# A change to a kernel

A Trainium2 kernel in raw Bass. Each change is traced through the code before it is run; then its result is given, and at the end why.

## The inputs

From the reference program:

~~~python
D_MODEL = 1024
BATCH = 1
SEQ = 512
DEPTH = 2
N_META = 16
Q_BLOCK = 128
GROUP_HEAD_DIM = 64
D_MIX = D_MODEL
ATTN_HEADS = 8
ATTN_HEAD_DIM = 64
D_ATTN = ATTN_HEADS * ATTN_HEAD_DIM
D_CONV = D_MIX // 4
D_SC = D_MIX - D_ATTN - D_CONV
CONV_KERNEL = 31
SC_KERNEL = 3
D_FF = 2816
FFN_KERNEL = 3
RMS_EPS = 1e-6
LN_EPS = 1e-5
IN_SPLITS = (D_ATTN, D_ATTN, D_ATTN, ATTN_HEADS,
             D_CONV, D_CONV,
             D_SC, D_SC, D_SC)
D_IN = sum(IN_SPLITS)
NEG_INF = -1e30
HEAD_DIM = 64
N_HEADS = D_MODEL // HEAD_DIM
N_MIXERS = 4
GROUP_HEADS = N_HEADS // N_MIXERS
GROUP_WIDTH = GROUP_HEADS * HEAD_DIM
D_FF_2 = 4 * D_MODEL
NORM_EPS = 1e-6
NEG_INF_2 = -1e30
FORCE = 1e30
TINY = 1e-30
N_BUCKETS = 32
MAX_DISTANCE = 128
N_BIAS_HEADS = 3 * GROUP_HEADS
MOBA_BLOCK = 256
MOBA_TOPK = 3
MOBA_Q_CHUNK = 64
NSA_KV_DIM = HEAD_DIM
CMP_LEN = 32
CMP_STRIDE = 16
CMP_HIDDEN = 256
SLC_LEN = 64
SLC_TOPN = 4
WINDOW = 512
DIFF_HALF = HEAD_DIM // 2
D_IN_2 = sum(SPLIT_SIZES)
def setup_inputs(seed=0):
    out = dict(first_inputs(seed))
    for name, value in second_inputs(seed + 1).items():
        if name != "x":
            out[name + "_2"] = value
    return out
def setup_inputs(seed=0):
    import zlib
    import numpy as np
    out = dict(_drawn_inputs(seed))
    spreads = {}
    factors = {'a_ln_b': 3.727,
     'norm_attn_2': 2.803,
     'cmp_pos_k_2': 8.0,
     'cmp_pos_v_2': 6.96,
     'cmp_k_w1_2': 3.24,
     'cmp_k_w2_2': 3.237,
     'diff_lambda_2': 8.0,
     'diff_subln_2': 4.67}
    for name, (base, spread) in spreads.items():
        noise = np.random.default_rng([zlib.crc32(name.encode()), seed]).standard_normal(out[name].shape)
        drawn = base * np.exp(spread * noise) if base else spread * noise
        out[name] = jnp.asarray(drawn.astype(out[name].dtype))
    for name, factor in factors.items():
        out[name] = (out[name] * factor).astype(out[name].dtype)
    return out
~~~

## The kernel

This version passes the check below. Parts that the changes do not touch are left out, as marked.

~~~python
from contextlib import ExitStack, nullcontext
import numpy as np
import concourse.bass as bass
from concourse import mybir
F32 = mybir.dt.float32
F32R = mybir.dt.float32r
ALU = mybir.AluOpType
ACT = mybir.ActivationFunctionType
AX_X = mybir.AxisListType.X
P = 128
D = 1024
KD = D // P
DEPTH = 2
# ... lines 14 to 16 left out
NEG = 1e30
DH = 64
# ... lines 19 to 25 left out
TB = SEQ
HEADS_B = 4
FF2 = 4096
N_CMP = 31
CMP_LEN, CMP_STRIDE, CMP_HID = 32, 16, 256
N_BUCKETS = 32
N_SLC, SLC_LEN, SLC_TOP = 8, 64, 4
# ... lines 33 to 35 left out
SLOT = 16 * UNIT
class Signal:
    def __init__(self, sem, per_layer, step=1):
        self.sem, self.per_layer, self.step = sem, per_layer, step
    def at(self, layer, n):
        return layer * (self.per_layer * self.step) + n * self.step
def pass_waits(eng, S):
    eng.sem_inc(S["passed"], 1)
# ... lines 44 to 53 left out
        self.nc, self.ctx = nc, ctx
    def sb(self, name, shape, dtype=F32):
        return self.ctx.enter_context(self.nc.sbuf_tensor(name, shape, dtype))
# ... lines 57 to 60 left out
    count, src = source
# ... lines 62 to 91 left out
    for c, (b_hi, _) in enumerate(b):
        mm = nc.tensor.matmul(out[c], a_lo, b_hi, start=False, stop=stop)
# ... lines 94 to 103 left out
def norm_stage(nc, S, layer, use, T, x, gain, out, residual=None, plain=False):
    ps, sq, rstd = S["psum"], S["scratch"], S["rstd"]
# ... lines 106 to 109 left out
        def _(act):
            for k in range(KD):
                nc.scalar.activation(sq[:, k, 0:T], x[:, k, 0:T], ACT.Square).then_inc(S["squared"].sem, 1)
            act.wait_ge(S["summed"].sem, S["summed"].at(layer, use + 1))
            nc.scalar.activation(split(rstd[:, 0:T], T), banks(ps, 0, T), ACT.Ln,
                                 bias=S["eps6"][:, 0:1]).then_inc(S["rooted"].sem, 1)
            act.wait_ge(S["rooted"].sem, S["rooted"].at(layer, use + 1))
            nc.scalar.activation(rstd[:, 0:T], rstd[:, 0:T], ACT.Exp, scale=-0.5).then_inc(S["rstd_ready"].sem, 1)
            if in_parts:
                for k in range(KD):
                    act.wait_ge(S["scaled"].sem, S["scaled"].at(layer, KD * use + k + 1))
                    nc.scalar.activation(out[0][:, k, 0:T], sq[:, k, 0:T], ACT.Copy).then_inc(S["rounded"].sem, 1)
        @block.tensor
        def _(pe):
            for k in range(KD):
                pe.wait_ge(S["squared"].sem, S["squared"].at(layer, KD * use + k + 1))
                for c, (c0, cn) in enumerate(chunks(T)):
                    last = nc.tensor.matmul(ps[:, c, 0:cn], S["mean_mat"][:, :], sq[:, k, c0:c0 + cn],
                                            start=(k == 0), stop=(k == KD - 1))
            last.then_inc(S["summed"].sem, 1)
        @block.vector
        def _(dve):
            dve.wait_ge(S["rstd_ready"].sem, S["rstd_ready"].at(layer, use + 1))
            for k in range(KD + 2):
                if k < KD:
                    nc.vector.scalar_tensor_tensor(out=value[:, k, 0:T], in0=x[:, k, 0:T], scalar=gain[:, k:k + 1],
                                                   in1=rstd[:, 0:T], op0=ALU.mult,
                                                   op1=ALU.mult).then_inc(S["scaled"].sem, 1)
                if k >= 2 and residual is not None:
                    dve.wait_ge(S["scaled"].sem, S["scaled"].at(layer, KD * use + k - 1))
                    nc.vector.tensor_tensor(residual[:, k - 2, 0:T], residual[:, k - 2, 0:T], out[:, k - 2, 0:T], ALU.add)
                elif k >= 2 and in_parts:
                    dve.wait_ge(S["rounded"].sem, S["rounded"].at(layer, KD * S["split_norm"][use] + k - 1))
                    nc.vector.tensor_tensor(out[1][:, k - 2, 0:T], sq[:, k - 2, 0:T],
                                            out[0][:, k - 2, 0:T].bitcast(F32), ALU.subtract)
def linear_stage(nc, S, W, layer, T, weights, slots, x, base, mm_base, part_base, free_base, then,
                 units=KD, tile_parts=1, evacuate="copy", out=None, out_parts=None):
    ps, mm_done, free, w_lo = S["psum"], W["mm_done"], S["psum_free"], W["w_lo"]
# ... lines 148 to 156 left out
        def _(sp):
            ring_feed(sp, W, layer, base, w_lo, lambda j: j * per_slot + (part_base + per_slot),
                      (slots, weights), then)
        @block.tensor
        def _(pe):
            with pe.Fori(0, rounds) as it:
                for j in range(4):
                    b, first, last = j // tile_parts, j % tile_parts == 0, (j + 1) % tile_parts == 0
                    if first:
                        pe.wait_ge(free.sem, free.at(layer, it * bufs + (free_base + b + 1)))
                    pe.wait_ge(w_lo.sem, w_lo.at(layer, it * 4 + (part_base + j + 1)))
                    for k in range(units):
                        kx, cols = (j % tile_parts) * units + k, slice(k * UNIT, (k + 1) * UNIT)
                        mm = product(nc, [ps[:, wide * b + c, 0:cn] for c, (_, cn) in enumerate(chunks(T))],
                                     (W["hi"][:, j % 2, cols], W["lo"][:, j % 2, cols]),
                                     [(x_hi[:, kx, c0:c0 + cn], x_lo[:, kx, c0:c0 + cn]) for c0, cn in chunks(T)],
                                     first and k == 0, last and k == units - 1)
                    mm.then_inc(mm_done.sem, 1)
# ... lines 175 to 237 left out
def fox_stage(nc, S, layer, M):
    ps, ident = S["psum"], S["ident"]
# ... lines 240 to 248 left out
        M[x] for x in ("meta_q", "meta_n", "meta_top", "meta_sum", "meta_p", "meta_pt"))
    scored, maxed, joined, split_top, turned, rows_out = (
        S[x] for x in ("fx_scored", "fx_maxed", "fx_joined", "fx_split_top", "fx_turned", "fx_rows_out"))
    score_t, probs, mixed, copied, logged, inverted, scaled = (
        S[x] for x in ("fx_score_t", "fx_probs", "fx_mixed", "fx_copied", "fx_logged", "fx_inverted", "fx_scaled"))
# ... lines 254 to 269 left out
    with nc.Block() as block:
        @block.tensor
        def _(pe):
            def score(pair, u):
# ... lines 274 to 286 left out
                for h in range(2):
                    rows = slice(DH * h, DH * (h + 1))
# ... lines 289 to 295 left out
            def transposed(pair, jj):
# ... lines 297 to 314 left out
                for h in range(2):
                    rows = slice(DH * h, DH * (h + 1))
# ... lines 317 to 375 left out
        def _(act):
# ... lines 377 to 386 left out
            def log_sums(pair):
# ... lines 388 to 390 left out
                for h in range(2):
                    rows, other = slice(DH * h, DH * (h + 1)), slice(DH * (1 - h), DH * (2 - h))
# ... lines 393 to 416 left out
        def _(dve):
# ... lines 418 to 450 left out
            def copy_mixed(pair):
                dve.wait_ge(mixed.sem, mixed.at(layer, K * (pair + 1)))
                for h in range(2):
                    rows = slice(DH * h, DH * (h + 1))
# ... lines 455 to 460 left out
            for pair in range(PAIRS):
# ... lines 462 to 466 left out
                else:
# ... lines 468 to 480 left out
                    for h in range(2):
                        rows = slice(DH * h, DH * (h + 1))
# ... lines 483 to 486 left out
        def _(pool):
# ... lines 488 to 491 left out
            pass_waits(pool, S)
            for part, w in enumerate((qk_hi, qk_lo)):
                for h in range(2):
                    rows = slice(DH * h, DH * (h + 1))
# ... lines 496 to 499 left out
            pass_waits(pool, S)
            for pair in range(PAIRS):
                pool.wait_ge(copied.sem, copied.at(layer, pair + 1))
# ... lines 503 to 519 left out
def in_stage_a(nc, S, W, layer, A, M):
    ps, mm_done, w_lo = S["psum"], W["mm_done"], W["w_lo"]
# ... lines 522 to 541 left out
    with nc.Block() as block:
        @block.sync
        def _(sp):
            full = W["full"]
            for j in range(12):
                sp.wait_ge(w_lo.sem, w_lo.at(layer, 2 * j + 2 if j < 5 else QK + 2 * (j - 5)))
                src = A["win"][layer, j + 2] if j < 10 else A["wout"][layer, j - 10]
                sp.dma_start(W["tiles"][:, j % 2, :], src).then_inc(full[j % 2], 16)
        @block.tensor
        def _(pe):
# ... lines 552 to 568 left out
            pass_waits(pe, S)
# ... lines 570 to 611 left out
        def _(act):
# ... lines 613 to 656 left out
            for half in range(2):
                nc.scalar.activation(f_rows[64 * half:64 * half + HEADS_A, :], fx[:, :], ACT.Copy).then_inc(f_step.sem, 1)
# ... lines 659 to 771 left out
def head_norm_stage(nc, S, layer, M):
    ps, y, sq = S["psum"], M["y"], S["scratch"]
# ... lines 774 to 776 left out
        S[x] for x in ("hn_sq", "hn_pe", "hn_ln", "hn_root", "hn_dve", "hn_high"))
    with nc.Block() as block:
        @block.tensor
        def _(pe):
            for k in range(KD):
                pe.wait_ge(hn_sq.sem, hn_sq.at(layer, k + 1))
                if k >= 4:
                    pe.wait_ge(hn_ln.sem, hn_ln.at(layer, k - 3))
                for c, (c0, cn) in enumerate(chunks(TA)):
                    mm = nc.tensor.matmul(ps[:, 2 * (k % 4) + c, 0:cn], S["mean64"][:, :], sq[:, k, c0:c0 + cn],
                                          start=True, stop=True)
                mm.then_inc(hn_pe.sem, 1)
        @block.scalar
        def _(act):
            for k in range(KD):
                nc.scalar.activation(sq[:, k, :], y[:, k, :], ACT.Square).then_inc(hn_sq.sem, 1)
            for k in range(KD):
                act.wait_ge(hn_pe.sem, hn_pe.at(layer, k + 1))
                nc.scalar.activation(split(sq[:, k, :], TA), banks(ps, 2 * (k % 4), TA), ACT.Ln,
                                     bias=S["eps6"][:, 0:1]).then_inc(hn_ln.sem, 1)
            for k in range(KD + 2):
                if k < KD:
                    act.wait_ge(hn_ln.sem, hn_ln.at(layer, k + 1))
                    nc.scalar.activation(sq[:, k, :], sq[:, k, :], ACT.Exp, scale=-0.5).then_inc(hn_root.sem, 1)
                if k >= 2:
                    act.wait_ge(hn_dve.sem, hn_dve.at(layer, k - 1))
                    nc.scalar.activation(u_hi[:, k - 2, :], y[:, k - 2, :], ACT.Copy).then_inc(hn_high.sem, 1)
        @block.vector
        def _(dve):
            for k in range(KD + 2):
                if k < KD:
                    dve.wait_ge(hn_root.sem, hn_root.at(layer, k + 1))
                    nc.vector.scalar_tensor_tensor(out=y[:, k, :], in0=y[:, k, :], scalar=g[:, k:k + 1],
                                                   in1=sq[:, k, :], op0=ALU.mult,
                                                   op1=ALU.mult).then_inc(hn_dve.sem, 1)
                if k >= 2:
                    dve.wait_ge(hn_high.sem, hn_high.at(layer, k - 1))
                    nc.vector.tensor_tensor(u_lo[:, k - 2, :], y[:, k - 2, :], u_hi[:, k - 2, :].bitcast(F32),
                                            ALU.subtract)
def up_stage_a(nc, S, W, layer, A, M, hid):
    ps, mm_done, w_lo = S["psum"], W["mm_done"], W["w_lo"]
    u_hi, u_lo = M["u"]
    free, convolved, activated, gated = S["psum_free"], S["ff_conv"], S["ff_act"], S["ff_gated"]
    multiplied, high_out = S["ff_mult"], S["ff_high"]
# ... lines 821 to 824 left out
    with nc.Block() as block:
        @block.sync
        def _(sp):
            ring_feed(sp, W, layer, base, w_lo, lambda j: j * 2 + (part_base + 2),
                      (FF_PAIRS, lambda j: A["wup"][layer, j]), lambda j: A["wdown"][layer, j])
        @block.tensor
        def _(pe):
            with pe.Fori(0, rounds) as it:
                for j in range(4):
                    pe.wait_ge(free.sem, free.at(layer, it * 4 + (free_base + j + 1)))
                    pe.wait_ge(w_lo.sem, w_lo.at(layer, it * 4 + (part_base + j + 1)))
                    for k in range(KD):
                        cols = slice(k * UNIT, (k + 1) * UNIT)
                        mm = product(nc, [ps[:, 2 * j + c, 0:cn] for c, (_, cn) in enumerate(chunks(TA))],
                                     (W["hi"][:, j % 2, cols], W["lo"][:, j % 2, cols]),
                                     [(u_hi[:, k, c0:c0 + cn], u_lo[:, k, c0:c0 + cn]) for c0, cn in chunks(TA)],
                                     k == 0, k == KD - 1)
                    mm.then_inc(mm_done.sem, 1)
        @block.scalar
        def _(act):
# ... lines 845 to 847 left out
            def step(it, last):
                for j in range(4):
# ... lines 850 to 853 left out
                    nc.scalar.activation(split(z_pad[:, j, TAPS_SHORT - 1:TAPS_SHORT - 1 + TA], TA),
                                         banks(ps, 2 * j, TA), ACT.Copy).then_inc(free.sem, 1)
                    if j % 2 == 1:
                        act.wait_ge(convolved.sem, convolved.at(layer, it * 4 + (4 + j)))
                        nc.scalar.activation(cv[:, j - 1, :], cv[:, j - 1, :], ACT.Silu).then_inc(activated.sem, 1)
                        act.wait_ge(multiplied.sem, multiplied.at(layer, it * 2 + (j // 2 + 1)))
                        nc.scalar.activation(hid[0][:, it * 2 + j // 2, :], cv[:, j, :], ACT.Copy).then_inc(high_out.sem, 1)
# ... lines 861 to 866 left out
        def _(dve):
            def low(it, j):
                weight_low(nc, dve, W, layer, j % 2, (j // 2) % 2, (j % 2) * LOT, LOT, it * 4 + (part_base + j + 1))
            def step(it, last):
                for j in range(4):
# ... lines 872 to 885 left out
                    if j % 2 == 1:
                        dve.wait_ge(activated.sem, activated.at(layer, m + 1))
                        dve.wait_ge(convolved.sem, convolved.at(layer, it * 4 + (4 + j + 1)))
                        nc.vector.tensor_tensor(cv[:, j, :], cv[:, j - 1, :], cv[:, j, :],
                                                ALU.mult).then_inc(multiplied.sem, 1)
# ... lines 891 to 897 left out
def first_stack(nc, G, A, h):
    with ExitStack() as ctx:
        sb = Scope(nc, ctx).sb
        def sem(name):
            return ctx.enter_context(nc.semaphore(name))
        def signal(name, per_layer, step=1):
            return Signal(sem(name), per_layer, step)
# ... lines 905 to 914 left out
        M = {"col": col, "steps": STEPS_A, "strip": strip, "strip_meta": strip_meta, "fixed": fixed}
        ring = {"tiles": G["ring"], "full": [sem(f"slot{s}_full_a") for s in range(2)],
                "mm_done": signal("mm_done_a", MM_A), "per_layer": SLOTS_A,
                "w_hi": signal("w_hi_a", LOTS_A), "w_lo": signal("w_lo_a", LOTS_A)}
        S = dict(G["consts"])
        S.update(
            psum=G["psum"], rstd=rstd, ones=ones, split_norm={0: 0, 2: 1},
# ... lines 922 to 934 left out
        for name in ("hn_sq", "hn_pe", "hn_ln", "hn_root", "hn_dve", "hn_high"):
            S[name] = signal(name, KD)
        for name, per in (("scored", 20), ("maxed", 20), ("joined", 4), ("split_top", 8), ("turned", 4), ("rows_out", 4),
                          ("score_t", 20), ("probs", 20), ("mixed", 20), ("copied", 4), ("logged", 8), ("inverted", 4),
                          ("scaled", 4)):
            S["fx_" + name] = signal("fx_" + name, per)
        consts_in, masks_in = sem("consts_in_a"), sem("masks_in_a")
        with nc.Block() as block:
            @block.sync
            def _(sp):
                sp.dma_start(G["ring"][:, 0, 0:8 * P], A["fixed_a"]).then_inc(consts_in, 16)
# ... lines 946 to 951 stand in the diff
            @block.scalar
            def _(act):
                act.wait_ge(consts_in, 16)
                nc.scalar.activation(fixed[:, :], G["ring"][:, 0, 0:8 * P], ACT.Copy)
        def weight_parts(scope, name, units=KD):
            hi, lo = scope.parts(name, 2, units * UNIT)
            return {**ring, "hi": hi, "lo": lo}
        def mixer(layer, scope):
# ... lines 960 to 972 left out
            with nc.Block() as block:
                @block.sync
                def _(sp):
                    sp.dma_start(cols[:, :], A["cols_a"][layer]).then_inc(S["cols_in"].sem, 16)
                    first_slots(sp, ring, lambda j: A["win"][layer, j])
                    sp.wait_ge(S["cols_in"].sem, S["cols_in"].at(layer, 1))
                    pass_waits(sp, S)
                @block.tensor
                def _(pe):
                    pe.sem_inc(ring["mm_done"].sem, 2)
                @block.vector
                def _(dve):
                    nc.vector.memset(M["a_pad"][:, :, 0:TAPS_LONG - 1], 0.0)
                    nc.vector.memset(M["p_pad"][:, :, 0:TAPS_SHORT - 1], 0.0)
                @block.gpsimd
                def _(pool):
                    ones = M["v"][:, :, :, DH:2 * DH].rearrange("p j n d -> p (j n) d")
                    nc.gpsimd.memset(ones, 1.0)
                    nc.gpsimd.memset(M["f_rows"][:, :].bitcast(F32), 0.0)
                    for w in M["qk"]:
                        nc.gpsimd.memset(w[:, 8 * TA:8 * TA + P].bitcast(F32), 0.0)
            with ExitStack() as inner:
                local = Scope(nc, inner)
# ... lines 996 to 999 left out
                    def _(pool):
                        for w in M["u_wide"]:
                            nc.gpsimd.memset(w[:, KD * TA:KD * TA + P].bitcast(F32), 0.0)
# ... lines 1003 to 1005 left out
            with ExitStack() as inner:
                local = Scope(nc, inner)
# ... lines 1008 to 1014 left out
            with ExitStack() as inner:
                local = Scope(nc, inner)
# ... lines 1017 to 1021 left out
        def glu(layer, scope):
            with ExitStack() as up_scope:
                hid = scope.parts("hid_a", FF_PAIRS, TA)
                local = Scope(nc, up_scope)
                M["u"] = local.parts("u_up_a", KD, TA)
                with ExitStack() as inner:
                    S["scratch"] = Scope(nc, inner).sb("squares_up_a", [P, KD, TA])
                    norm_stage(nc, S, layer, 2, TA, h, col("ffn_pre"), M["u"])
# ... lines 1030 to 1035 stand in the diff
                up_stage_a(nc, S, weight_parts(local, "w_up_a"), layer, A, M, hid)
            y = scope.sb("y_down_a", [P, KD, TA])
            with ExitStack() as inner:
                linear_stage(nc, S, weight_parts(Scope(nc, inner), "w_down_a", 11), layer, TA,
# ... lines 1040 to 1043 left out
        with nc.Fori(0, DEPTH) as layer:
# ... lines 1045 to 1053 left out
NEAR = 2 * P
ROW_LEN = 3 * P
FAR_LEN = 1024
# ... lines 1057 to 1063 left out
CMP_PAD = 32
# ... lines 1065 to 1073 left out
N_FIXED_B = 14 * P
# ... lines 1075 to 1080 left out
    + [{"q": F_NSQ + n, "k": "slc", "v": V_SLC, "strip": 4 + 2 * n, "y": Y_NS + n, "gate": 2 + n, "onto": True,
        "selected": True} for n in range(2)])
STEPS_B, HALF_ROW = 4, 48
# ... lines 1084 to 1103 stand in the diff
                sp.dma_start(h[:, :, :], A["x"]).then_inc(loaded, 16)
# ... lines 1105 to 1138 stand in the diff
                                          rows_of[:, c * ROW_LEN:(c + 1) * ROW_LEN], start=True, stop=True)
                mm.then_inc(multiplied, 1)
                for c in range(2):
# ... lines 1142 to 1156 stand in the diff
CONSTS_B = ("tri", "neg_ones", "mask01", "cover", "imp_scale", "imp_add", "tri8", "valid")
def load_constants_b(nc, A, M):
    consts_in = M["consts_in"]
# ... lines 1160 to 1168 stand in the diff
                act.dma_start(M["strips"][:, hd, :].rearrange("p (a c) -> p a c", a=2), src).then_inc(consts_in, 16)
def project_stage_b(nc, S, W, layer, A, M):
    ps, mm_done, w_lo = S["psum"], W["mm_done"], W["w_lo"]
    u_hi, u_lo = M["u"]
    fm_hi, fm_lo, plain, v = *M["fm"], M["plain"], M["v"]
# ... lines 1174 to 1179 left out
    with nc.Block() as block:
        @block.sync
        def _(sp):
            for js in range(2, 14):
                sp.wait_ge(w_lo.sem, w_lo.at(layer, 2 * (js - 1)))
                src = A["win_b"][layer, js] if js < 8 else A["wv_b"][layer, js - 8] if js < 12 else A["wcmp"][layer, js - 12]
                sp.dma_start(W["tiles"][:, js % 2, :], src).then_inc(W["full"][js % 2], 16)
# ... lines 1187 to 1192 stand in the diff
                        pe.wait_ge(low_out.sem, low_out.at(layer, L_SPLIT.index(p - 4) + 1))
                    else:
                        pe.wait_ge(high_out.sem, high_out.at(layer, p - 3))
# ... lines 1196 to 1219 left out
        def _(act):
            def high(p):
                act.wait_ge(W["full"][p // 2 % 2], slot_full(W, layer, p // 4 * 2, 0))
                act.wait_ge(mm_done.sem, mm_done.at(layer, used(p - 2) if p >= 2 else MM0))
                nc.scalar.activation(W["hi"][:, p % 2, :], W["tiles"][:, p // 2 % 2, p % 2 * n:(p % 2 + 1) * n],
                                     ACT.Copy).then_inc(W["w_hi"].sem, 1)
            def heads(dst, i, n_pairs, src):
                at = v[:, i, dst:dst + 192 * n_pairs].rearrange("p (n g d) -> p n g d", n=n_pairs, g=3)[:, :, 0:3:2, :]
                return nc.scalar.activation(at, src, ACT.Copy)
            high(0)
# ... lines 1230 to 1236 stand in the diff
                out = plain[:, p, :] if p < 4 else plain[:, 4, :] if p == L_CMP else fm_hi[:, L_SPLIT.index(p), :]
                scale = DH ** -0.5 if p in L_QUERY else (DH // 2) ** -0.5 if p in L_HALF_QUERY else 1.0
                nc.scalar.activation(out, ps[:, p % 4, :], ACT.Copy, scale=scale).then_inc(high_out.sem, 1)
# ... lines 1240 to 1257 left out
        def _(dve):
# ... lines 1259 to 1262 left out
            for p in range(LOTS - 2):
                low(p + 2)
                if p in L_SPLIT:
                    at = L_SPLIT.index(p)
                    dve.wait_ge(high_out.sem, high_out.at(layer, p + 1))
                    scale = DH ** -0.5 if p in L_QUERY else (DH // 2) ** -0.5 if p in L_HALF_QUERY else 1.0
                    nc.vector.scalar_tensor_tensor(out=fm_lo[:, at, :], in0=ps[:, p % 4, :], scalar=scale,
                                                   in1=fm_hi[:, at, :].bitcast(F32), op0=ALU.mult,
# ... lines 1271 to 1276 stand in the diff
                    nc.gpsimd.memset(groups[:, :, n_, 1, :], 1.0)
EXP_BOUND, GELU_BOUND = 40.0, 25.0
STICK_UNITS = [(it, st) for it in range(2) for st in (3, 2, 1, 0)]
def stick_stage(nc, S, ring, layer, A, M):
    ps, w, mm_done, plain, v, col, y = S["psum"], ring["tiles"], ring["mm_done"], M["plain"], M["v"], M["col"], M["y"]
# ... lines 1282 to 1286 left out
    xb, hg, hgv = M["xb"], M["hg"], M["hgv"]
# ... lines 1288 to 1295 left out
    with nc.Block() as block:
        @block.sync
        def _(sp):
            ring_feed(sp, ring, layer, base, mm_done, lambda j: j + (mm_base + 1),
                      (4, lambda j: A["wcmp"][layer, j]), lambda j: A["wout_b"][layer, j])
        @block.tensor
        def _(pe):
            def compress(kv, s):
                if s == 0:
                    pe.wait_ge(blocks_in.sem, blocks_in.at(layer, kv + 1))
                pe.wait_ge(ring["full"][s], slot_full(ring, layer, base, kv))
# ... lines 1307 to 1314 left out
            def z_term(g):
                it, st = STICK_UNITS[g]
                if g >= 3:
                    pe.wait_ge(weight.sem, weight.at(layer, g - 2))
                    pass_waits(pe, S)
                for hh in range(2):
                    rows = slice(DH * hh, DH * (hh + 1))
# ... lines 1322 to 1324 left out
            def logits(g):
# ... lines 1326 to 1328 left out
                pass_waits(pe, S)
# ... lines 1330 to 1332 left out
                        nc.tensor.matmul(out[:, P * (jt - st):n], M["neg_ones"][:, :], term(jt)[:, hh, :],
                                         start=False, stop=False, skip_group_check=True)
                    nc.tensor.matmul(out[:, 0:P], ident_r, mask_r, start=False, stop=False, skip_group_check=True)
                    mm = nc.tensor.matmul(out, M["tri"][:, :], term(st)[:, hh, :], start=False, stop=True,
                                          skip_group_check=True)
                mm.then_inc(logit.sem, 1)
            def mix(g):
# ... lines 1340 to 1343 left out
                pass_waits(pe, S)
                for hh in range(2):
                    rows = slice(DH * hh, DH * (hh + 1))
# ... lines 1347 to 1407 left out
        def _(dve):
# ... lines 1409 to 1431 left out
                nc.vector.tensor_tensor(diag, diag, M["mask01"][:, :].unsqueeze(1).to_broadcast([P, 2, P]),
                                        ALU.mult).then_inc(softplus.sem, 1)
            bound_of(0)
            bound_of(1)
            for kv in range(2):
                rows = slice(64 * kv, 64 * kv + 64)
# ... lines 1438 to 1454 left out
            nc.vector.memset(hgv[:, :, :], 0.0).then_inc(cleared.sem, 1)
            nc.vector.memset(M["v_cmp"][:, :, :], 0.0).then_inc(cleared.sem, 1)
# ... lines 1457 to 1494 left out
            for h in range(HEADS_B):
                rows = slice(CMP_PAD * h, CMP_PAD * (h + 1))
                nc.vector.tensor_copy(M["v_cmp"][rows, h // 2, DH * (h % 2):DH * (h % 2 + 1)], ps[rows, 7, 192:192 + DH])
            dve.wait_ge(mixed.sem, mixed.at(layer, U))
            nc.vector.tensor_copy(y[:, Y_SB + 1, :], ps[:, 6, :])
def attend_stage_b(nc, S, layer, M):
    ps, ident, fix = S["psum"], S["ident"], M["fix"]
    fm, crossed, v, y, strips = M["fm"], M["crossed"], M["v"], M["y"], M["strips"]
    prob, junk, top, top_turned, top_rows, sums, part_y, gate = (
        M[x] for x in ("prob", "junk", "top", "top_turned", "top_rows", "sums", "part_y", "gate"))
    cn, cmax, csum, pc, k_cmp, v_cmp = (M[x] for x in ("cn", "cmax", "csum", "pc", "k_cmp", "v_cmp"))
    imp, gt, eq, rank = (M[x] for x in ("imp", "gt", "eq", "rank"))
    scored, maxed, joined, split_top, turned, rows_out = (
        S["at_" + x] for x in ("scored", "maxed", "joined", "split_top", "turned", "rows_out"))
    score_t, biased, probs, mixed, copied, logged, inverted, pooled = (
# ... lines 1510 to 1515 left out
    def rows(u, h):
        at = DH * h + 32 * u.get("half", 0)
# ... lines 1518 to 1532 left out
    with nc.Block() as block:
        @block.tensor
        def _(pe):
            def score(n, step):
# ... lines 1537 to 1541 left out
                if step == 0 and n:
                    pe.wait_ge(rows_out.sem, rows_out.at(layer, n))
                    side_read(n - 1)
                pass_waits(pe, S)
# ... lines 1546 to 1558 left out
            def turn_top(n):
# ... lines 1560 to 1564 left out
                mm.then_inc(turned.sem, 1)
            def side(n):
                if n == 0:
                    pe.wait_ge(side_dve.sem, side_dve.at(layer, D_C0 + 8))
                    pass_waits(pe, S)
# ... lines 1570 to 1576 left out
                        mm = nc.tensor.matmul(ps[:, 1, N_SLC * i:N_SLC * (i + 1)], pc[:, P * i:P * (i + 1)], M["cover"][:, :],
                                              start=True, stop=True)
# ... lines 1579 to 1593 left out
            def transposed(n, step):
# ... lines 1595 to 1601 left out
                if step == 0:
                    pe.wait_ge(rows_out.sem, rows_out.at(layer, n + 1))
                pass_waits(pe, S)
# ... lines 1605 to 1615 left out
            def mix(n, step):
# ... lines 1617 to 1619 left out
                if step == 0 and n:
                    pe.wait_ge(copied.sem, copied.at(layer, n))
                    pe.wait_ge(logged.sem, logged.at(layer, 2 * n))
                pass_waits(pe, S)
# ... lines 1624 to 1645 left out
            for n in range(6):
                if n >= 2:
                    pe.wait_ge(gate_out.sem, gate_out.at(layer, n - 1))
                pass_waits(pe, S)
# ... lines 1650 to 1666 left out
        def _(act):
# ... lines 1668 to 1699 left out
            nc.scalar.activation(M["gate_rows"][0:12, :], ps[0:12, 4, :], ACT.Copy).then_inc(side_act.sem, 1)
            act.wait_ge(side_dve.sem, side_dve.at(layer, D_C0 + 3))
            nc.scalar.activation(cn[:, :], cn[:, :], ACT.Exp).then_inc(side_act.sem, 1)
            for n in range(6):
                act.wait_ge(gate_pe.sem, gate_pe.at(layer, n + 1))
                nc.scalar.activation(gate[:, n, :], ps[:, 4 + n % 2, :], ACT.Copy).then_inc(gate_out.sem, 1)
            act.wait_ge(side_pe.sem, side_pe.at(layer, C_TURNED))
            nc.scalar.activation(pc[:, :], ps[:, 1, :], ACT.Copy).then_inc(side_act.sem, 1)
# ... lines 1708 to 1719 left out
        def _(dve):
# ... lines 1721 to 1725 left out
            def maxima(n, step):
                u, i = UNITS_B[n], K - 1 - step
                w = P * (i + 1)
                near, far = min(w, NEAR), w - min(w, NEAR)
# ... lines 1730 to 1734 left out
                pass_waits(dve, S)
# ... lines 1736 to 1746 left out
            def split_maxima(n):
                dve.wait_ge(maxed.sem, maxed.at(layer, K * (n + 1)))
                dve.wait_ge(joined.sem, joined.at(layer, n + 1))
                if n:
                    dve.wait_ge(turned.sem, turned.at(layer, n))
# ... lines 1752 to 1764 left out
            def rows_of_maxima(n):
                dve.wait_ge(turned.sem, turned.at(layer, n + 1))
                nc.vector.tensor_copy(top_rows[:, :], ps[:, 0, :]).then_inc(rows_out.sem, 1)
# ... lines 1768 to 1775 left out
            def copy_mixed(n):
# ... lines 1777 to 1787 left out
                last.then_inc(copied.sem, 1)
# ... lines 1789 to 1808 left out
                    then(nc.vector.tensor_tensor(by_i, by_i, M["valid"][:, :].unsqueeze(2).to_broadcast([P, 4, HEADS_B]), ALU.mult))
# ... lines 1810 to 1816 left out
                then(nc.vector.tensor_tensor(flat, ps[:, 1, 0:4 * N_SLC], M["imp_scale"][:, :], ALU.mult))
            def select():
# ... lines 1819 to 1822 left out
                then(nc.vector.tensor_tensor(flat, flat, M["imp_add"][:, :], ALU.add))
                nc.vector.tensor_tensor(gt[:, :, :, :], other, own, ALU.is_gt)
                then(nc.vector.tensor_tensor(eq[:, :, :, :], other, own, ALU.is_equal))
                tri8 = M["tri8"][:, :].rearrange("p (j k) -> p j k", j=N_SLC).unsqueeze(1).to_broadcast(wide)
# ... lines 1827 to 1864 left out
        def _(pool):
# ... lines 1866 to 1870 left out
            for n, u in enumerate(UNITS_B):
                out = part_y[:, :] if u.get("onto") else y[:, u["y"], :]
                pool.wait_ge(copied.sem, copied.at(layer, n + 1))
# ... lines 1874 to 1887 left out
def split_y_stage(nc, S, layer, y, parts):
    y_high = S["y_high"]
    with nc.Block() as block:
        @block.scalar
        def _(act):
            for k in range(KD):
                nc.scalar.activation(parts[0][:, k, :], y[:, k, :], ACT.Copy).then_inc(y_high.sem, 1)
        @block.vector
        def _(dve):
            for k in range(KD):
                dve.wait_ge(y_high.sem, y_high.at(layer, k + 1))
                nc.vector.tensor_tensor(parts[1][:, k, :], y[:, k, :], parts[0][:, k, :].bitcast(F32), ALU.subtract)
def second_stack(nc, G, A, h_all, out):
    h = h_all[:, :, META:TA]
    with ExitStack() as ctx:
        sb = Scope(nc, ctx).sb
        def sem(name):
            return ctx.enter_context(nc.semaphore(name))
        def signal(name, per_layer, step=1):
            return Signal(sem(name), per_layer, step)
        cols = sb("cols_b", [P, N_COLS_B])
        strips = sb("strips", [P, 3 * HEADS_B, 2 * NEAR])
        fixed = sb("fixed_b", [P, N_FIXED_B], F32R)
# ... lines 1911 to 1913 left out
        def col(name):
            return cols[:, COLS_B[name][0]:COLS_B[name][1]]
        M = {"col": col, "strips": strips, "fixed": fixed, "ring": G["ring"],
# ... lines 1917 to 1923 stand in the diff
                            ("cover", [P, N_SLC]), ("imp_scale", [P, 4 * N_SLC]),
# ... lines 1925 to 1932 stand in the diff
        S = dict(G["consts"])
        S.update(
            psum=G["psum"], rstd=sb("rstd_b", [P, TB]), split_norm={0: 0, 1: 1}, rounded=signal("rounded_b", 2 * KD),
# ... lines 1936 to 1942 stand in the diff
            lam_step=signal("lam_step", 5), gelu=signal("gelu", 7), cmp_placed=signal("cmp_placed", 1),
            crossed=signal("crossed", 1), sb_cleared=signal("sb_cleared", 2),
            sb_z=signal("sb_z", 8), sb_bounded=signal("sb_bounded", 8), sb_ln=signal("sb_ln", 16), sb_softplus=signal("sb_softplus", 16),
            sb_logit=signal("sb_logit", 8), sb_weight=signal("sb_weight", 8), sb_mixed=signal("sb_mixed", 8),
            sb_stored=signal("sb_stored", 1), y_high=signal("y_high_b", KD),
            side_pe=signal("side_pe", 8), side_act=signal("side_act", 9), side_dve=signal("side_dve", 21),
            gate_pe=signal("gate_pe", 6), gate_out=signal("gate_out", 6), at_cleared=signal("at_cleared", 2))
        U = len(UNITS_B)
        for name, per in (("scored", U * STEPS_B), ("maxed", U * STEPS_B), ("joined", U), ("split_top", 2 * U), ("turned", U),
                          ("rows_out", U), ("score_t", U * STEPS_B), ("biased", U * STEPS_B), ("probs", U * STEPS_B),
                          ("mixed", U * STEPS_B), ("copied", U), ("logged", 2 * U), ("inverted", U),
                          ("pooled", pool_steps(U))):
            S["at_" + name] = signal("at_" + name, per)
        load_constants_b(nc, A, M)
        def weight_parts(scope, name):
            hi, lo = scope.parts(name, 2, KD * UNIT)
            return {**ring, "hi": hi, "lo": lo}
        def mixer(layer, scope):
# ... lines 1961 to 1972 stand in the diff
                def _(pe):
                    pe.sem_inc(ring["mm_done"].sem, 2)
            with ExitStack() as inner:
                local = Scope(nc, inner)
                M["u"] = local.parts("u_in_b", KD, TB)
                W = weight_parts(local, "w_in_b")
# ... lines 1979 to 1982 left out
            with ExitStack() as inner:
                local = Scope(nc, inner)
# ... lines 1985 to 2000 left out
            with ExitStack() as inner:
                local = Scope(nc, inner)
# ... lines 2003 to 2027 left out
            def _(sp):
                sp.dma_start(cols[:, 0:KD], A["final_g"]).then_inc(final_in, 16)
                sp.wait_ge(final_in, 16)
# ... lines 2031 to 2035 left out
            def _(sp):
                sp.dma_start(out, result[:, :, :]).then_inc(out_done, 16)
                sp.wait_ge(out_done, 16)
def constants_b():
# ... lines 2040 to 2046 left out
    fwd = np.zeros((N_BUCKETS + 1, 1024), np.float32)
# ... lines 2048 to 2057 left out
    turn = np.zeros((P, P))
    for head in range(HEADS_B):
        for block in range(N_CMP):
# ... lines 2061 to 2066 left out
    cover = np.zeros((HEADS_B, CMP_PAD, N_SLC))
# ... lines 2068 to 2073 left out
    out["tri8"] = np.tile((np.arange(8)[None, :] < np.arange(8)[:, None]).reshape(1, -1), (P, 1))
    valid = np.ones((P, 4))
# ... lines 2076 to 2094 left out
    at = np.cumsum([0] + sizes)
# ... lines 2096 to 2185 left out
def build(nc, A, out):
    with ExitStack() as ctx:
        def sb(name, shape):
            return ctx.enter_context(nc.sbuf_tensor(name, shape, F32))
        h = sb("h", [P, KD, TA])
        ring = sb("ring", [P, 2, SLOT])
        psum = ctx.enter_context(nc.psum_tensor("psum", [P, 8, 512], F32))
# ... lines 2193 to 2202 stand in the diff
        second_stack(nc, G, A, h, out)
def kernel(**inputs):
    import concourse.bacc as bacc
# ... lines 2206 to 2210 left out
    A = {k[3:]: nc.dram_tensor(k, v.shape, mybir.dt.from_np(v.dtype), kind="ExternalInput").ap()
# ... lines 2212 to 2217 left out
~~~

## The check

Each version is built for the chip and then run in the instruction-level simulator with its race detector on. The run must end, and the outputs must be finite and agree with the reference within bounds. A version can fail by a data race, a semaphore race, a deadlock, NaN or inf, wrong values, a read of memory that it has not written, or a refusal by the build. The simulator fills memory that was never written with NaN and refuses most reads of bytes that still belong to an earlier tile. The race detector takes semaphore waits and drains, with what follows from them, as order. Queue order serves between TensorE's matmuls and transposes, except in the row-tile case below; on another engine it does not order a compute instruction's write after an earlier compute instruction's read, whatever the distance. It also counts as data races, when nothing orders them, two engines on one PSUM bank and 32-partition quadrant, reads included; two matmuls from different row tiles of one tiling mode into one bank and quadrant; and two Pool instructions in which different Q7 cores both read or both write the same 16 partitions, the cores being counted from each operand's start partition. A wait on an engine's compute instruction covers its earlier compute instructions. Most reads of SBUF or PSUM bytes last written under another tensor's name are refused, padding included.

## Change 1, to the kernel above

~~~diff
--- before.py
+++ after.py
@@ -946,6 +946,7 @@
                 sp.dma_start(strip[:, :], A["mask_a"]).then_inc(masks_in, 16)
                 sp.dma_start(strip_meta[:, :], A["mask_meta"]).then_inc(masks_in, 16)
                 sp.wait_ge(masks_in, 32)
+                sp.wait_ge(G["rows_out"], 32)
             @block.vector
             def _(dve):
                 nc.vector.memset(ones[:, :], 1.0)
@@ -1030,6 +1031,10 @@
                 M["z_pad"] = local.sb("z_pad", [P, 4, TA + TAPS_SHORT - 1])
                 M["cv"] = local.sb("convolved", [P, 4, TA])
                 with nc.Block() as block:
+                    @block.gpsimd
+                    def _(pool):
+                        src = bass.AP(G["near_rows"].tensor, 0, [[ROW_LEN, 6 * HEADS_B], [0, P], [1, ROW_LEN]])
+                        pool.dma_start(G["near_copies"].rearrange("h a p x -> (h a) p x"), src).then_inc(G["copies_out"].sem, 16)
                     @block.vector
                     def _(dve):
                         nc.vector.memset(M["z_pad"][:, :, 0:TAPS_SHORT - 1], 0.0)
@@ -1084,20 +1089,17 @@
 def pool_steps(n):
     return sum(1 + ("gate" in u) + bool(u.get("onto")) for u in UNITS_B[:n])
 def bias_rows_stage(nc, G, A, ctx, h):
-    ps, cbias = G["psum"], G["cbias"]
+    ps, ring = G["psum"], G["ring"]
     def sem(name):
         return ctx.enter_context(nc.semaphore(name))
     loaded, tables_in = sem("loaded"), sem("tables_in")
-    one_row, multiplied, copied, row_out, far_in, turned = (
-        sem("bias_" + x) for x in ("one_row", "multiplied", "copied", "row_out", "far_in", "turned"))
-    near_rows, far_rows = G["near_rows"], G["far_rows"]
+    one_row, multiplied, copied = (sem("bias_" + x) for x in ("one_row", "multiplied", "copied"))
+    rows, far = ring[0:3 * HEADS_B, 1, 0:2 * ROW_LEN], ring[0:HEADS_B, 1, 2 * ROW_LEN:2 * ROW_LEN + FAR_LEN]
     names = ("ident", "mean_mat", "mean256", "mean64")
     with ExitStack() as inner:
         local = Scope(nc, inner)
         table, rows_of = local.sb("table", [N_BUCKETS + 1, 3 * HEADS_B]), local.sb("rows_of", [N_BUCKETS + 1, 2 * ROW_LEN])
-        fwd, turn = local.sb("fwd", [N_BUCKETS + 1, FAR_LEN]), local.sb("turn_blocks", [P, P])
-        rows, far = local.sb("rows", [3 * HEADS_B, 2 * ROW_LEN]), local.sb("far_rows_out", [HEADS_B, FAR_LEN])
-        shifted = local.sb("far_shifted", [P, TB])
+        fwd = local.sb("fwd", [N_BUCKETS + 1, FAR_LEN])
         with nc.Block() as block:
             @block.sync
             def _(sp):
@@ -1105,34 +1107,23 @@
                 for n in names:
                     sp.dma_start(G["consts"][n][:, :], A[n]).then_inc(loaded, 16)
                 sp.wait_ge(copied, 2)
-                sp.dma_start(near_rows, rows[:, :]).then_inc(row_out, 16)
-                sp.dma_start(far_rows, far[:, :]).then_inc(row_out, 16)
-                sp.wait_ge(row_out, 32)
-                for hd in range(HEADS_B):
-                    src = bass.AP(far_rows.tensor, hd * FAR_LEN, [[CMP_STRIDE, CMP_PAD], [1, TB]])
-                    sp.dma_start(shifted[CMP_PAD * hd:CMP_PAD * (hd + 1), :], src).then_inc(far_in, 16)
+                sp.dma_start(G["near_rows"], rows).then_inc(G["rows_out"], 16)
+                sp.dma_start(G["far_rows"], far).then_inc(G["rows_out"], 16)
                 sp.wait_ge(loaded, 16 * (1 + len(names)))
-                src = bass.AP(near_rows.tensor, 0, [[ROW_LEN, 6 * HEADS_B], [0, P], [1, ROW_LEN]])
-                sp.dma_start(G["near_copies"].rearrange("h a p x -> (h a) p x"), src).then_inc(G["copies_out"], 16)
             @block.scalar
             def _(act):
                 act.dma_start(table[0:N_BUCKETS, :], A["rel_bias"]).then_inc(tables_in, 16)
                 act.dma_start(rows_of[:, :], A["onehot_rows"]).then_inc(tables_in, 16)
                 act.dma_start(fwd[:, :], A["onehot_fwd"]).then_inc(tables_in, 16)
-                act.dma_start(turn[:, :], A["turn_blocks"]).then_inc(tables_in, 16)
                 act.wait_ge(multiplied, 1)
-                nc.scalar.activation(rows[:, :].rearrange("p (c n) -> p c n", c=2),
+                nc.scalar.activation(rows.rearrange("p (c n) -> p c n", c=2),
                                      ps[0:3 * HEADS_B, 0:2, 0:ROW_LEN], ACT.Copy).then_inc(copied, 1)
                 act.wait_ge(multiplied, 2)
-                nc.scalar.activation(far[:, :].rearrange("p (c n) -> p c n", c=2), ps[0:HEADS_B, 2:4, :],
+                nc.scalar.activation(far.rearrange("p (c n) -> p c n", c=2), ps[0:HEADS_B, 2:4, :],
                                      ACT.Copy).then_inc(copied, 1)
-                act.wait_ge(turned, 1)
-                act.wait_ge(one_row, 2)
-                nc.scalar.activation(cbias[:, :, :, 0:N_CMP],
-                                     ps[:, 4, :].rearrange("p (i h c) -> p i h c", i=4, h=HEADS_B)[:, :, :, 0:N_CMP], ACT.Copy)
             @block.tensor
             def _(pe):
-                pe.wait_ge(tables_in, 64)
+                pe.wait_ge(tables_in, 48)
                 pe.wait_ge(one_row, 1)
                 for c in range(2):
                     mm = nc.tensor.matmul(ps[0:3 * HEADS_B, c, 0:ROW_LEN], table[:, :],
@@ -1142,15 +1133,9 @@
                     mm = nc.tensor.matmul(ps[0:HEADS_B, 2 + c, :], table[:, HEADS_B:2 * HEADS_B],
                                           fwd[:, 512 * c:512 * (c + 1)], start=True, stop=True)
                 mm.then_inc(multiplied, 1)
-                pe.wait_ge(far_in, 16 * HEADS_B)
-                for i in range(4):
-                    mm = nc.tensor.matmul(ps[:, 4, P * i:P * (i + 1)], shifted[:, P * i:P * (i + 1)], turn[:, :],
-                                          start=True, stop=True)
-                mm.then_inc(turned, 1)
             @block.vector
             def _(dve):
                 nc.vector.memset(table[N_BUCKETS:N_BUCKETS + 1, :], 1.0).then_inc(one_row, 1)
-                nc.vector.memset(cbias[:, :, :, N_CMP:CMP_PAD], -NEG).then_inc(one_row, 1)
                 nc.vector.memset(G["consts"]["eps5"][:, :], 1e-5)
                 nc.vector.memset(G["consts"]["eps6"][:, :], 1e-6)
 N_CONST_LOADS_B = 8 + 3 * HEADS_B
@@ -1160,9 +1145,10 @@
     with nc.Block() as block:
         @block.scalar
         def _(act):
+            act.dma_start(M["turn_blocks"][:, :], A["turn_blocks"]).then_inc(M["turn_in"], 16)
             for name in CONSTS_B:
                 act.dma_start(M[name][:, :], A[name]).then_inc(consts_in, 16)
-            act.wait_ge(M["copies_out"], 16)
+            act.wait_ge(M["copies_out"].sem, M["copies_out"].at(DEPTH, 0))
             for hd in range(3 * HEADS_B):
                 src = bass.AP(M["near_copies"].tensor, hd * 2 * P * ROW_LEN + P - 1,
                               [[ROW_LEN - 1, P], [P * ROW_LEN, 2], [1, NEAR]])
@@ -1187,6 +1173,13 @@
             sp.wait_ge(M["consts_in"], 16 * N_CONST_LOADS_B)
         @block.tensor
         def _(pe):
+            pe.wait_ge(M["turn_in"], 16)
+            pe.wait_ge(S["far_in"].sem, S["far_in"].at(layer, HEADS_B))
+            pass_waits(pe, S)
+            for i in range(4):
+                mm = nc.tensor.matmul(ps[:, 7, P * i:P * (i + 1)], M["far_shifted"][:, P * i:P * (i + 1)],
+                                      M["turn_blocks"][:, :], start=True, stop=True)
+            mm.then_inc(S["far_turned"].sem, 1)
             for p in range(FM):
                 if p >= 4:
                     if p - 4 in L_SPLIT:
@@ -1230,7 +1223,11 @@
             high(1)
             act.wait_ge(S["fixed_in"].sem, S["fixed_in"].at(layer, 1))
             nc.scalar.activation(M["fixed"][:, :], M["fixed_staged"], ACT.Copy).then_inc(S["fixed_out"].sem, 1)
-            act.wait_ge(S["fixed_out"].sem, S["fixed_out"].at(layer, 1))
+            act.wait_ge(S["far_turned"].sem, S["far_turned"].at(layer, 1))
+            nc.scalar.activation(M["cbias"][:, :, :, 0:N_CMP],
+                                 ps[:, 7, :].rearrange("p (i h c) -> p i h c", i=4, h=HEADS_B)[:, :, :, 0:N_CMP],
+                                 ACT.Copy).then_inc(S["fixed_out"].sem, 1)
+            act.wait_ge(S["fixed_out"].sem, S["fixed_out"].at(layer, 2))
             for p in range(FM):
                 high(p + 2)
                 act.wait_ge(mm_done.sem, mm_done.at(layer, MM0 + p + 1))
@@ -1271,6 +1268,7 @@
                                                    op1=ALU.subtract).then_inc(low_out.sem, 1)
         @block.gpsimd
         def _(pool):
+            nc.gpsimd.memset(M["cbias"][:, :, :, N_CMP:CMP_PAD], -NEG)
             for at, n_pairs in ((V_MB, 2), (V_DF, 2), (V_SLC, 1), (V_WIN, 1)):
                 groups = v[:, :, at:at + 192 * n_pairs].rearrange("p j (n g d) -> p j n g d", n=n_pairs, g=3)
                 for n_ in range(n_pairs):
@@ -1917,7 +1915,7 @@
              "fix": lambda name: fixed[:, FIXED_B[name][0]:FIXED_B[name][1]]}
         for name, shape in (("gates", [P, 4, 12]), ("lam", [P, 2]), ("lam_products", [P, 64]), ("neg_lam", [P, 1]),
                             ("subln", [P, 1]), ("rank", [P, 4, N_SLC]), ("hg", [P, 2, CMP_PAD]),
-                            ("hgv", [P, 2, P]), ("v_cmp", [P, 2, P]),
+                            ("hgv", [P, 2, P]), ("cbias", [P, 4, HEADS_B, CMP_PAD]), ("turn_blocks", [P, P]), ("v_cmp", [P, 2, P]),
                             ("cmax", [P, 16]), ("csum", [P, 16]), ("top", [P, 2, 6]),
                             ("gelu_u", [P, P]), ("gelu_e", [P, P]), ("gelu_x", [P, P]),
                             ("tri", [P, P]), ("neg_ones", [P, P]), ("mask01", [P, P]),
@@ -1925,8 +1923,8 @@
                             ("imp_add", [P, 4 * N_SLC]), ("tri8", [P, N_SLC * N_SLC]), ("valid", [P, 4])):
             M[name] = sb(name, shape)
         M["k_cmp"] = [sb("k_cmp_" + x, [P, CMP_PAD], F32R) for x in ("hi", "lo")]
-        M["cbias"], M["near_copies"], M["copies_out"], M["consts_in"] = (
-            G["cbias"], G["near_copies"], G["copies_out"], sem("consts_in_b"))
+        M["near_copies"], M["copies_out"] = G["near_copies"], G["copies_out"]
+        M["consts_in"], M["turn_in"] = sem("consts_in_b"), sem("turn_in_b")
         ring = {"tiles": G["ring"], "full": [sem(f"slot{s}_full_b") for s in range(2)],
                 "mm_done": signal("mm_done_b", MM_B), "per_layer": SLOTS_B,
                 "w_hi": signal("w_hi_b", LOTS_B), "w_lo": signal("w_lo_b", LOTS_B)}
@@ -1936,7 +1934,8 @@
             sq_done=signal("sq_done", 32), sq_high=signal("sq_high", 32), sq_out=signal("sq_out", 2 * (16 + 4)),
             squared=signal("squared_b", 2 * KD), summed=signal("summed_b", 2), rooted=signal("rooted_b", 2),
             rstd_ready=signal("rstd_ready_b", 2), scaled=signal("scaled_b", 2 * KD), cols_in=signal("cols_in_b", 1, 16),
-            fixed_in=signal("fixed_in_b", 1, 16), fixed_out=signal("fixed_out_b", 1),
+            fixed_in=signal("fixed_in_b", 1, 16), fixed_out=signal("fixed_out_b", 2),
+            far_in=signal("far_in_b", HEADS_B, 16), far_turned=signal("far_turned_b", 1),
             psum_free=signal("psum_free_b", (8 + 4) + 2 * (16 + 4) + 2 * (8 + 2)),
             pj_high=signal("pj_high", 16), pj_low=signal("pj_low", len(L_SPLIT)), pj_tm=signal("pj_tm", 16),
             blocks_in=signal("blocks_in", 2), hidden=signal("hidden", 1), projected=signal("projected", 1),
@@ -1961,12 +1960,16 @@
             M["fm"] = scope.parts("fm", F_TILES, TB)
             M["v"], M["plain"] = scope.sb("v_tm", [P, 4, V_ALL]), scope.sb("plain", [P, 6, TB])
             M["fixed_staged"] = M["plain"][:, :, :].rearrange("p j t -> p (j t)")[:, 0:N_FIXED_B]
+            M["far_shifted"] = M["plain"][:, :, :].rearrange("p j t -> p (j t)")[:, N_FIXED_B:N_FIXED_B + TB]
             with nc.Block() as block:
                 @block.sync
                 def _(sp):
                     sp.dma_start(cols[:, :], A["cols_b"][layer]).then_inc(S["cols_in"].sem, 16)
                     first_slots(sp, ring, lambda j: A["win_b"][layer, j])
                     sp.dma_start(M["fixed_staged"], A["fixed_b"]).then_inc(S["fixed_in"].sem, 16)
+                    for hd in range(HEADS_B):
+                        src = bass.AP(G["far_rows"].tensor, hd * FAR_LEN, [[CMP_STRIDE, CMP_PAD], [1, TB]])
+                        sp.dma_start(M["far_shifted"][CMP_PAD * hd:CMP_PAD * (hd + 1), :], src).then_inc(S["far_in"].sem, 16)
                     sp.wait_ge(S["cols_in"].sem, S["cols_in"].at(layer, 1))
                     pass_waits(sp, S)
                 @block.tensor
@@ -2193,10 +2196,11 @@
         consts = {n: sb(n, [P, P]) for n in ("ident", "mean_mat", "mean256", "mean64")}
         consts["eps5"], consts["eps6"] = sb("eps5", [P, 1]), sb("eps6", [P, 1])
         consts["passed"] = ctx.enter_context(nc.semaphore("passed"))
-        G = {"ring": ring, "psum": psum, "consts": consts, "cbias": sb("cbias", [P, 4, HEADS_B, CMP_PAD]),
+        G = {"ring": ring, "psum": psum, "consts": consts,
              "near_rows": nc.dram_tensor("near_rows", (3 * HEADS_B, 2 * ROW_LEN), F32, kind="Internal").ap(),
              "near_copies": nc.dram_tensor("near_copies", (3 * HEADS_B, 2, P, ROW_LEN), F32, kind="Internal").ap(),
-             "copies_out": ctx.enter_context(nc.semaphore("copies_out")),
+             "copies_out": Signal(ctx.enter_context(nc.semaphore("copies_out")), 1, 16),
+             "rows_out": ctx.enter_context(nc.semaphore("rows_out")),
              "far_rows": nc.dram_tensor("far_rows", (HEADS_B, FAR_LEN), F32, kind="Internal").ap()}
         bias_rows_stage(nc, G, A, ctx, h)
         first_stack(nc, G, A, h)
~~~

### Trace

1. The hunks in diff order.
 - First-stack constants block: SP also waits `G["rows_out"]` at 32.
 - `glu`: a Pool DMA from DRAM `near_rows` to DRAM `near_copies`, incrementing `copies_out`, now inside the layer loop.
 - `bias_rows_stage`: `rows` and `far` become slices of ring slot 1. The shifted load, the turning matmuls, the `cbias` writes and the SP copy go. `tables_in` is awaited at 48.
 - `load_constants_b`: ACT loads `turn_blocks` on `turn_in`, and awaits `copies_out.at(DEPTH, 0)`.
 - `project_stage_b`: PE turns `far_shifted` into bank 7, ACT copies it to `cbias`, `fixed_out` counts 2, and Pool sets column 31.
 - `second_stack`: `cbias` and `turn_blocks` are allocated; new signals are `far_in` and `far_turned`; `far_shifted` is a view of `plain`; SP loads it in four DMAs.
 - `build`: `cbias` leaves G, `copies_out` becomes a Signal, and `rows_out` is new.

2. Ring slot 1 in the bias stage. `rows` takes elements 0..767 of partitions 0..11, and `far` takes 768..1791 of partitions 0..3. The two do not overlap. The sizes agree with `near_rows` (12, 768) and `far_rows` (4, 1024). ACT writes both, incrementing `copied` to 2, and SP waits `copied` 2 before either DMA. Could the first weight load overwrite the slot while the DMAs still read it? `first_slots(sp, ring, ...)` is issued by SP after the constants block, where SP passed `sp.wait_ge(G["rows_out"], 32)`. Two DMAs of 16 make 32, so both have finished. The `fixed_a` load in that block goes to slot 0. Closed by the added wait.

3. Removed waits of the bias stage. Three loads remain on `tables_in` (`table`, `rows_of`, `fwd`), so 48 is all of them. `one_row` now receives one increment and PE waits for 1. `multiplied` still reaches 2. `loaded` is still awaited. The local tensors are read only by PE, and ACT waits on PE's results, so no DMA outlives their scope with a source inside it. This closes on the counts.

4. Far rows into `far_shifted`. `plain` holds 6*512 = 3072 elements per partition. `fixed_staged` takes 0..1791, and `far_shifted` takes 1792..2303. The last source element of a head is 31*16 + 511 = 1007, below 1024. SP, which awaited `rows_out` itself, issues these reads, so the DRAM bytes are written. PE waits `far_in.at(layer, HEADS_B)`: 64 in layer 0 and 128 in layer 1, the full sum of four DMAs each time. No partial count can meet it.

5. Does the projection overwrite `far_shifted` too early? Its columns lie under `plain[:, 3, :]` (1536..2047) and `plain[:, 4, :]` (2048..2559). ACT writes them in the `p` loop, after `act.wait_ge(S["far_turned"].sem, ...)`. The last of the four turning matmuls increments that signal, and TensorE completes matmuls in order. The `fixed_out` wait at `at(layer, 2)` counts the `fixed` copy and the `cbias` copy: 2, then 4. Closed.

6. Bank 7. PE writes four 128-column products with `start=True, stop=True`, filling 512 fp32. The Trainium skill's PSUM page says a first matmul clears written bits, not data, so the earlier columns survive. Nothing accumulates. ACT reads the bank after `far_turned`. The printed feature-major passes use banks `p % 4`, hence 0..3. From p = 4 PE waits on `high_out` or `low_out`, both of which follow ACT's copy: DVE's `low_out` comes after a `high_out` wait. Any later PE write to bank 7 is therefore behind the read. The token-major lines are left out, but they follow those waits. Closed.

7. Can the new waits form a cycle? ACT runs `high(0)` and `high(1)` first; their `mm_done` bound is MM0, supplied by `pe.sem_inc(ring["mm_done"].sem, 2)`. PE needs only `turn_in` and `far_in`, both DMAs issued in earlier blocks. ACT then needs PE's turning, which needs nothing more of ACT. `turn_in` stays at 16, and both layers wait for 16. No cycle.

8. `cbias`. ACT writes columns 0..30 of each group, and Pool's memset writes column 31. The bytes are disjoint and all 32 columns are filled under the new name. Pool touches SBUF only, which is legal. Its consumer's lines in `attend_stage_b` are left out; that is a later block. Growth in the second stack is `turn_blocks`, 512 bytes per partition, since `cbias` only moved. The total cannot be formed.

9. The copied rows. The source pattern `[[ROW_LEN, 24], [0, P], [1, ROW_LEN]]` repeats source rows, which a DMA may do. The destination `(h a) p x` names each element once: 24*128*384 fp32, 4,718,592 bytes. A Pool DMA from DRAM to DRAM with equal dtype is legal. The near rows were awaited by SP in an earlier block.

10. Trips of that DMA. `glu` belongs to the first stack's layers, in `with nc.Fori(0, DEPTH) as layer:`, whose body is left out; `at(DEPTH, 0)` = 2*16 + 0 = 32 shows one issue per layer.
 - Layer 0: Pool issues the whole copy, and `copies_out` goes towards 16.
 - Layer 1: Pool issues the same copy to the same bytes, towards 32.
 - After the loop: ACT waits 32, so the strip loads read after both.
 
 What orders the second write after the first? The Pool body in `glu` is only the source pattern and `pool.dma_start(...)`. It has no wait on `copies_out`. The only printed wait on that signal is ACT's, after the loop.

11. Could something else serve as that order? The blocks between the layers order engine instructions, but the first copy's completion is reported only through `copies_out`, which nobody awaits there. The skill's DMA page says two DMAs on one engine or queue are not ordered, and that nothing orders them across the 16 engines; the order available is the full completion semaphore. A drain on Pool could count only if it covered outstanding DMA writes, and no printed line shows that. So both copies write the same DRAM bytes with no happens-before between them. The data are identical, so the values stay right; a detector of unordered accesses looks at the bytes, not the values.

12. Is the semaphore itself at fault? With two copies possibly in flight, partial counts mix, yet 32 needs every increment of both. That wait is sound, and ACT's strip reads are ordered after both copies.

13. Weighing. The ring reuse, the `plain` overlay, bank 7 and the counts all close on printed lines. The one open place is the copy of 4.7 MB issued once per layer into `near_copies`, with no wait between issue 0 and issue 1. Two writes to the same DRAM that nothing orders form a data race, met when layer 1 reaches `glu`. The remaining doubt is whether the block ends or the loop edge wait for DMAs, which no printed line settles. The forecast is a data race on `near_copies`.

Verdict before the run: it fails with a data race (chance of passing: 38 in 100).

### Result

The version passed the check.

## Why change 1 passed

A near version failed with a semaphore race:

~~~text
SemaphoreRace: PE (I-13983) waits for semaphore $162 consts_in_b >= 16, which can be met by Activation (I-6244) (incremented it to 16) and also by Activation (I-6265) (incremented it to 336): on hardware the wait may pass after either.
~~~

From that version to this one:

~~~diff
--- before.py
+++ after.py
@@ -1139,6 +1139,6 @@
                 nc.vector.memset(G["consts"]["eps5"][:, :], 1e-5)
                 nc.vector.memset(G["consts"]["eps6"][:, :], 1e-6)
-N_CONST_LOADS_B = 9 + 3 * HEADS_B
-CONSTS_B = ("turn_blocks", "tri", "neg_ones", "mask01", "cover", "imp_scale", "imp_add", "tri8", "valid")
+N_CONST_LOADS_B = 8 + 3 * HEADS_B
+CONSTS_B = ("tri", "neg_ones", "mask01", "cover", "imp_scale", "imp_add", "tri8", "valid")
 def load_constants_b(nc, A, M):
     consts_in = M["consts_in"]
@@ -1146,4 +1146,5 @@
         @block.scalar
         def _(act):
+            act.dma_start(M["turn_blocks"][:, :], A["turn_blocks"]).then_inc(M["turn_in"], 16)
             for name in CONSTS_B:
                 act.dma_start(M[name][:, :], A[name]).then_inc(consts_in, 16)
@@ -1173,5 +1174,5 @@
         @block.tensor
         def _(pe):
-            pe.wait_ge(M["consts_in"], 16)
+            pe.wait_ge(M["turn_in"], 16)
             pe.wait_ge(S["far_in"].sem, S["far_in"].at(layer, HEADS_B))
             pass_waits(pe, S)
@@ -1923,5 +1924,6 @@
             M[name] = sb(name, shape)
         M["k_cmp"] = [sb("k_cmp_" + x, [P, CMP_PAD], F32R) for x in ("hi", "lo")]
-        M["near_copies"], M["copies_out"], M["consts_in"] = G["near_copies"], G["copies_out"], sem("consts_in_b")
+        M["near_copies"], M["copies_out"] = G["near_copies"], G["copies_out"]
+        M["consts_in"], M["turn_in"] = sem("consts_in_b"), sem("turn_in_b")
         ring = {"tiles": G["ring"], "full": [sem(f"slot{s}_full_b") for s in range(2)],
                 "mm_done": signal("mm_done_b", MM_B), "per_layer": SLOTS_B,
~~~

The place most easily broken is the new PE wait in `project_stage_b`. PE needs `turn_blocks` landed, and the passing version gives that load a semaphore of its own: `.then_inc(M["turn_in"], 16)`, met by `pe.wait_ge(M["turn_in"], 16)`. Only that one DMA increments `turn_in`, so 16 means that this load has finished.

In the near version `turn_blocks` was the first of 9 + 12 = 21 loads on `consts_in`, and PE waited for 16. Those loads total 21 × 16 = 336, the message's second value; any of them could bring the count to 16, and the message names two Activation DMAs, I-6244 and I-6265. The rule behind the message: an increment that a wait does not count must be ordered after that wait or after the increments that it counts, and nothing orders these loads so. The Trainium skill's DMA page supports it: DMAs on one queue need not complete in order, and two in flight sharing a semaphore can fill each other's count. So PE could have read `turn_blocks` before it landed. The remaining `consts_in` wait asks for the whole sum, 16 × 20 = 320.

The two `near_copies` writes across layers are not reported. Likely the end of a block or the loop edge orders them; the printed lines do not show which.

The trace in hindsight. Steps 11 and 13 went wrong; what step 10 states, two issues and no printed wait between them, is true. Step 11 says of the two copies "no happens-before between them", and step 13 turns that into the forecast while admitting that the block end or loop edge might wait for DMAs. It took the lack of a printed wait on `copies_out` as the lack of any order; the run reported no race there. What supplies the order is not printed, so that point should have stayed open. The pass settles nothing about two such copies on a chip.

Step 7 did visit the deciding place, but only for deadlock: "`turn_in` stays at 16, and both layers wait for 16." It never asked why `turn_blocks` is kept out of `CONSTS_B`. The printed code shows it: `act.dma_start(M["turn_blocks"][:, :], A["turn_blocks"]).then_inc(M["turn_in"], 16)` stands beside a loop putting many loads on `consts_in`, which can only be awaited at its total. Step 12's count on `copies_out`, 2 × 16 = 32, is right.

To carry over. When one load out of a group must be awaited early, check that its semaphore counts that DMA alone, or that the wait asks for the full sum of every DMA incrementing it, apart from those ordered after the wait or after the DMAs that it counts; issue order on a queue does not make the first 16 belong to the first load.
